# A change to a kernel

A Trainium2 kernel in raw Bass. Each change is traced through the code before it is run; then its result is given, and at the end why.

## The inputs

From the reference program:

~~~python
D_MODEL = 1024
BATCH = 1
SEQ = 1024
DEPTH = 2
DEC_BATCH = 1
DEC_SEQ = 512
PAST_LEN = 128
GRID_W = 64
NA_HEADS = 8
NA_HEAD_DIM = 64
NA_WIN_ROWS = 8
NA_WIN_COLS = 16
NA_W = NA_HEADS * NA_HEAD_DIM
CONV_CH = 512
CONV_WIDTH = 31
MLA_HEADS = 8
MLA_NOPE = 64
MLA_ROPE = 32
MLA_V = 64
Q_LORA = 256
KV_LORA = 128
ROPE_THETA = 10000.0
ATTN_BLOCK = 128
MLA_W = MLA_HEADS * MLA_V
FNET_GROUPS = 4
FNET_GROUP_DIM = 128
FNET_W = FNET_GROUPS * FNET_GROUP_DIM
PLE_DIM = 256
EPS = 1e-6
N_EVEN = (DEPTH + 1) // 2
N_ODD = DEPTH // 2
EVEN_SPLITS = (NA_W, NA_W, NA_W, NA_W, CONV_CH, CONV_CH, CONV_CH)
ODD_SPLITS = (Q_LORA, KV_LORA, MLA_ROPE, MLA_W, FNET_W, FNET_W)
EVEN_IN = sum(EVEN_SPLITS)
ODD_IN = sum(ODD_SPLITS)
kernel_name = "hybrid_natten_conformer_mla_fnet_encoder"
_drawn_inputs = setup_inputs
def setup_inputs(seed: int = 0) -> dict:
    key = jax.random.key(seed)
    ks = jax.random.split(key, 24)
    f32 = jnp.float32
    def nrm(k, shape, fan_in):
        return jax.random.normal(k, shape, f32) * (fan_in ** -0.5)
    def gain(k, shape):
        return 1.0 + 0.02 * jax.random.normal(k, shape, f32)
    return {
        "x_prompt": jax.random.normal(ks[0], (BATCH, SEQ, D_MODEL), f32),
        "x_sample": jax.random.normal(ks[1], (DEC_BATCH, DEC_SEQ, D_MODEL), f32),
        "p_prompt": jax.random.normal(ks[2], (DEPTH, BATCH, SEQ, PLE_DIM), f32),
        "p_sample": jax.random.normal(ks[3], (DEPTH, DEC_BATCH, DEC_SEQ, PLE_DIM), f32),
        "g_pre": gain(ks[4], (DEPTH, D_MODEL)),
        "g_post": gain(ks[5], (DEPTH, D_MODEL)),
        "w_ple": nrm(ks[6], (DEPTH, PLE_DIM, D_MODEL), PLE_DIM),
        "w_ple_gate": nrm(ks[7], (DEPTH, D_MODEL, D_MODEL), D_MODEL),
        "w_in_e": nrm(ks[8], (N_EVEN, D_MODEL, EVEN_IN), D_MODEL),
        "rpb": 0.1 * jax.random.normal(ks[9], (N_EVEN, NA_HEADS, 2 * NA_WIN_ROWS - 1, 2 * NA_WIN_COLS - 1), f32),
        "dw_w": nrm(ks[10], (N_EVEN, CONV_WIDTH, CONV_CH), CONV_WIDTH),
        "dw_b": 0.02 * jax.random.normal(ks[11], (N_EVEN, CONV_CH), f32),
        "cln_g": gain(ks[12], (N_EVEN, CONV_CH)),
        "cln_b": 0.02 * jax.random.normal(ks[13], (N_EVEN, CONV_CH), f32),
        "w_out_e": nrm(ks[14], (N_EVEN, NA_W + CONV_CH, D_MODEL), NA_W + CONV_CH),
        "w_in_o": nrm(ks[15], (N_ODD, D_MODEL, ODD_IN), D_MODEL),
        "q_norm_g": gain(ks[16], (N_ODD, Q_LORA)),
        "kv_norm_g": gain(ks[17], (N_ODD, KV_LORA)),
        "w_uq": nrm(ks[18], (N_ODD, Q_LORA, MLA_HEADS * (MLA_NOPE + MLA_ROPE)), Q_LORA),
        "w_ukv": nrm(ks[19], (N_ODD, KV_LORA, MLA_HEADS * (MLA_NOPE + MLA_V)), KV_LORA),
        "w_out_o": nrm(ks[20], (N_ODD, MLA_W + FNET_W, D_MODEL), MLA_W + FNET_W),
    }
def setup_inputs(seed=0):
    import zlib
    import numpy as np
    out = dict(_drawn_inputs(seed))
    spreads = {}
    factors = {'g_post': 2.951,
     'rpb': 3.265,
     'cln_g': 3.467,
     'cln_b': 3.714,
     'q_norm_g': 8.0,
     'kv_norm_g': 8.0}
    for name, (base, spread) in spreads.items():
        noise = np.random.default_rng([zlib.crc32(name.encode()), seed]).standard_normal(out[name].shape)
        drawn = base * np.exp(spread * noise) if base else spread * noise
        out[name] = __import__('jax').numpy.asarray(drawn.astype(out[name].dtype))
    for name, factor in factors.items():
        out[name] = (out[name] * factor).astype(out[name].dtype)
    return out
~~~

## The kernel

This version passes the check below. Parts that the changes do not touch are left out, as marked.

~~~python
import math
from contextlib import ExitStack
import concourse.bass as bass
from concourse import mybir
import numpy as np
F32 = mybir.dt.float32
F32R = mybir.dt.float32r
ALU = mybir.AluOpType
ACT = mybir.ActivationFunctionType
AX = mybir.AxisListType
P = 128
D = 1024
# ... lines 13 to 17 left out
HALF = 512
HEADS = 8
DH = 64
ROPE = 32
PLE = 256
GRID = 64
# ... lines 24 to 28 left out
QCOLS = PAIRCOLS // 4
# ... lines 30 to 38 left out
class Ctx:
# ... lines 40 to 54 left out
    def sem(self, name):
        s = self.nc.alloc_semaphore(name=name)
        self.sems.append(s)
        return s
# ... lines 59 to 83 left out
    def sb(self, name, shape, dt=F32):
        return self.stack.enter_context(self.nc.sbuf_tensor(name, shape, dt))
# ... lines 86 to 93 left out
    def sb(self, name, shape, dt=F32):
        off = -(-self.at // 32) * 32
        self.at = off + 4 * math.prod(shape[1:])
        return self.nc.alloc_sbuf_tensor_at(name, list(shape), dt, offset=off)
# ... lines 98 to 106 left out
def split_quarter(g, pool, n):
    pair = max(i for i in range(len(PAIRS)) if QBASE[i] <= n)
    off = (n - QBASE[pair]) * QCOLS
    hi = g.W[0][:, pair % 2, off:off + QCOLS]
    lo = g.W[1][:, pair % 2, off:off + QCOLS]
    raw = g.raw[:, n % 2, :]
    pool.wait_ge(g.raw_loaded[n % 2], 16 * (n // 2 + 1))
    pool.tensor_tensor(hi, raw, g.zero[:, 0:1].broadcast_to([P, QCOLS]), ALU.add).then_inc(g.w_hi, 1)
    pool.wait_ge(g.w_hi, n + 1)
    pool.tensor_tensor(lo, raw, hi.bitcast(F32), ALU.subtract).then_inc(g.w_ready, 1)
def high_quarter(g, act, n):
# ... lines 118 to 120 left out
    act.copy(g.W[0][:, pair % 2, off:off + QCOLS], g.raw[:, n % 2, :]).then_inc(g.w_hi, 1)
# ... lines 122 to 137 left out
def rms_scale(pool, g, ss, n, done, base):
    w = ss.shape[-1]
    pool.tensor_scalar(ss, ss, 1.0 / n, EPS, ALU.mult, ALU.add).then_inc(done, 1)
    pool.wait_ge(done, base + 1)
    pool.tensor_tensor(ss, ss, g.mhalf[:, 0:1].broadcast_to([P, w]), ALU.pow).then_inc(done, 1)
# ... lines 143 to 146 left out
def project(g, pe, name, fm, order, psum, unit0, free, done, banks=8, width=HALF, step=None):
    for j in range(12):
# ... lines 149 to 164 left out
        mm.then_inc(done, 1)
# ... lines 166 to 168 left out
def in_even(g, na, os):
    nc = g.nc
    names = ["u0", "u1", "q", "v", "k", "ga", "gb"]
    sb = g.region(g.after_rows).sb
# ... lines 173 to 189 left out
    squared, scaled, scaling, htr, h_hi, h_lo = [g.sem("ie_" + n) for n in ("squared", "scaled", "scaling", "htr", "h_hi", "h_lo")]
# ... lines 191 to 198 left out
    st = ExitStack()
    ps = st.enter_context(nc.psum_tensor("ie_ps", [P, 6, HALF], F32))
    ps_n = st.enter_context(nc.psum_tensor("ie_ps_n", [P, 2, HALF], F32))
# ... lines 202 to 211 left out
    for n in names:
        for j in range(12):
            kinds.append("tanh_u" if n[0] == "u" and j % 2 == 0 else "u" if n[0] == "u" else
                         "gate" if n[0] == "g" else "v" if n == "v" else "copy")
# ... lines 216 to 221 left out
    for kd in kinds:
        by_act.append(by_act[-1] + (kd in ("tanh_u", "copy", "v")))
        by_dve.append(by_dve[-1] + (kd not in ("tanh_u", "v")))
        slot.append(sum(x in ("copy", "gate") for x in kinds[:len(slot)]) if kd in ("copy", "gate") else None)
        hi_slot.append(sum(x in ("copy", "v") for x in kinds[:len(hi_slot)]) if kd in ("copy", "v") else None)
# ... lines 227 to 274 left out
    def _(sp):
# ... lines 276 to 296 left out
        for u, kd in enumerate(kinds):
# ... lines 298 to 310 left out
            if kd in ("copy", "gate"):
# ... lines 312 to 316 left out
                if kd == "copy":
# ... lines 318 to 325 left out
            if u == Y0 - 4:
# ... lines 327 to 332 left out
                for i in range(2):
                    sp.dma_start(cln[:, i], g.cln[i:i + 1, :].broadcast_to([P, HALF])).then_inc(cln_in, 16)
# ... lines 335 to 337 left out
    first = lambda part, n: w_at(g, names[0], part, n * QCOLS, QCOLS)
    @g.cur.gpsimd
    def _(pool):
        def mix(j):
# ... lines 342 to 345 left out
            pool.tensor_tensor(at, at, yb[j % 3], ALU.mult).then_inc(mixed, 1)
# ... lines 347 to 355 left out
        pool.wait_ge(scaled, 4)
        for n in range(4):
            pool.wait_ge(g.w_hi, n + 1)
            pool.tensor_tensor(first(1, n), first_raw(n), first(0, n).bitcast(F32), ALU.subtract).then_inc(g.w_ready, 1)
# ... lines 360 to 379 left out
    def _(act):
# ... lines 381 to 388 left out
        def first_high(n):
            act.wait_ge(w_in[n], 16)
            act.copy(first(0, n), first_raw(n)).then_inc(g.w_hi, 1)
        def rows_high(v):
            k, b = GROUPS[v]
            act.wait_ge(htr, v + 1)
            act.activation(g.XT[0][:, k, b * 512:(b + 1) * 512], turned_at(v), ACT.Copy, scale=gpre[:, k:k + 1]).then_inc(h_hi, 1)
# ... lines 396 to 404 left out
        for u, kd in enumerate(kinds):
# ... lines 406 to 416 left out
            if Y0 <= u < Y0 + NT:
# ... lines 418 to 421 left out
                act.activation(thy, yb[t % 3], ACT.Tanh, scale=2.0).then_inc(y_tanhed, 1)
# ... lines 423 to 425 left out
            if kd in ("tanh_u", "gate"):
# ... lines 427 to 429 left out
                w = act.activation(th[:, i % 2], ps[:, u % 6], ACT.Tanh, scale=0.5)
                w.then_inc(tanhed if kd == "gate" else ev_act, 1)
            else:
# ... lines 433 to 436 left out
                act.activation(by_tile(n, dst), from_rows(n, ps[:, u % 6]), ACT.Copy, scale=SCALE[n]).then_inc(ev_act, 1)
    @g.cur.vector
    def _(dve):
        def scale_rows(b):
            dve.wait_ge(scaling, 2 * (b + 1))
            for t in range(4 * b, 4 * b + 4):
                dve.tensor_scalar(x_at(t), x_at(t), ss[:, t:t + 1], None, ALU.mult).then_inc(scaled, 1)
        def rows_low(v):
            k, b = GROUPS[v]
            dve.wait_ge(h_hi, v + 1)
            dve.scalar_tensor_tensor(g.XT[1][:, k, b * 512:(b + 1) * 512], turned_at(v), gpre[:, k:k + 1],
                                     g.XT[0][:, k, b * 512:(b + 1) * 512].bitcast(F32), ALU.mult, ALU.subtract).then_inc(h_lo, 1)
# ... lines 449 to 456 left out
        def u_unit(u):
# ... lines 458 to 463 left out
            dve.scalar_tensor_tensor(ubuf[:, cc, UOFF[b]:UOFF[b] + 512], th[:, i % 2], 1.0, ps[:, u % 6],
                                     ALU.add, ALU.mult).then_inc(ev_dve, 1)
        def gate_unit(u):
# ... lines 467 to 471 left out
            dve.scalar_tensor_tensor(stage[:, s % 4], th[:, i % 2], 1.0, ps[:, u % 6],
                                     ALU.add, ALU.mult).then_inc(ev_dve, 1)
        def conv_step(cc, s):
            base = (TAPS + 1) * cc + s
            if s == 0:
# ... lines 477 to 482 left out
                dve.tensor_scalar(acc[:], ubuf[:, cc, 0:CW], wconv[:, cc, 0:1], None, ALU.mult).then_inc(taps, 1)
                return
            dve.wait_ge(taps, base)
            if s < TAPS:
                dve.scalar_tensor_tensor(acc[:], ubuf[:, cc, s:s + CW], wconv[:, cc, s:s + 1], acc[:],
                                         ALU.mult, ALU.add).then_inc(taps, 1)
            else:
                dve.tensor_scalar(ubuf[:, cc, 0:CW], acc[:], 0.5, wconv[:, cc, TAPS:TAPS + 1], ALU.mult, ALU.add).then_inc(taps, 1)
        def low_unit(u):
# ... lines 492 to 498 left out
            for at in parts:
                low = dve.scalar_tensor_tensor(dst[at], src[at], SCALE[n], high[at], ALU.mult, ALU.subtract)
            low.then_inc(ev_dve, 1)
        def normalised(t):
# ... lines 503 to 507 left out
            if t == 0:
                dve.wait_ge(cln_in, 32)
                dve.tensor_scalar(cln, cln, 0.25, None, ALU.mult).then_inc(cln_ready, 1)
# ... lines 511 to 514 left out
            dve.tensor_scalar(y, ps_n[:, t % 2], mv[:, t % 2, 0:1], mv[:, t % 2, 1:2], ALU.subtract, ALU.mult).then_inc(yrow, 1)
            dve.wait_ge(yrow, 3 * t + 1)
            dve.tensor_tensor(y, y, cln[:, 0], ALU.mult).then_inc(yrow, 1)
# ... lines 518 to 520 left out
            dve.scalar_tensor_tensor(y, thy, 1.0, y, ALU.add, ALU.mult).then_inc(urow, 1)
        for u, kd in enumerate(kinds):
# ... lines 523 to 535 left out
            elif kd == "copy":
# ... lines 537 to 540 left out
    def _(pe):
# ... lines 542 to 548 left out
        def turn_group(v):
            k, b = GROUPS[v]
            pe.wait_ge(scaled, 4 * (b + 1))
# ... lines 552 to 571 left out
    st.close()
NG = NT // 2
class Pipeline:
    CREDITS = {"scored": 0, "minned": 2, "exped": 0, "turned": 3, "hi": 0, "lo": 2, "weighed": NG + 1,
              "copied": 1, "back": 2, "inverted": 0, "normed": 1, "prepped": 1}
# ... lines 577 to 597 left out
def attention_tail(g, pl, ps_pv, ps_back, pv_sb, sums, rinv, fold, fold_in):
    def act_copy(act, h6, q):
        pl.wait(act, "weighed", h6 + q + 1)
        pl.wait(act, "back", h6 + q - 1)
        act.copy(pv_sb[:, q % 2], ps_pv[:, 0:256]).then_inc(pl["copied"], 1)
    def pe_back(pe, h6, q):
        pe.wait_ge(fold_in, 16)
        pl.wait(pe, "copied", h6 + q + 1)
        pl.wait(pe, "normed", h6 + q)
        for a in range(2):
            mm = pe.matmul(ps_back[:, a * DH:(a + 1) * DH], pv_sb[:, q % 2, a * P:(a + 1) * P], fold[:], start=True, stop=True)
        mm.then_inc(pl["back"], 1)
    def dve_invert(dve, h6, q):
        dve.reciprocal(rinv[:, q % 2], sums[:, q % NG]).then_inc(pl["inverted"], 1)
    def dve_norm(dve, h6, q, dst):
        pl.wait(dve, "back", h6 + q + 1)
        pl.wait(dve, "inverted", h6 + q + 1)
        dve.tensor_tensor(dst, ps_back[:, 0:P].rearrange("p (a d) -> p a d", a=2),
                          rinv[:, q % 2].rearrange("p (a o) -> p a o", o=1).broadcast_to([P, 2, DH]),
                          ALU.mult).then_inc(pl["normed"], 1)
# ... lines 618 to 621 left out
NA_U = 6
NA_TILE = [(2, cb) for cb in range(4)] + [(b, cb) for cb in range(4) for b in range(2)]
NA_QPOS = [4 * b + cb for b, cb in NA_TILE]
NA_KEYS = [3 if b < 2 else 2 for b, cb in NA_TILE]
NA_KEY0 = (0, 1, 4)
class EvenHeads:
    def __init__(self, g):
        self.g = g
        e = g.early
        self.xt = e[:, 0:1536].rearrange("p (a k) -> p a k", a=3)
        self.T = e[:, 1536:3840].rearrange("p (b a k) -> p b a k", b=2, a=3)
        self.v_raw = e[:, 3840:5376].rearrange("p (w d) -> p w d", d=DH)
        self.rowm = e[:, 5376:6144].rearrange("p (b k) -> p b k", b=2)
        self.K = g.W[0][:, 1, 0:TOK]
# ... lines 636 to 644 stand in the diff
    def load_first_rows(self, sp):
        self.load_rows(sp, 0)
        sp.dma_start(self.rowm.rearrange("p b k -> p (b k)"), self.g.c_rowm).then_inc(self.rowm_in, 16)
# ... lines 648 to 654 stand in the diff
        load_head(self.g, sp, 0, self.K, self.Q1, self.Q2, self.qk_in)
    def clear_first(self, dve, mm_done, used):
        dve.wait_ge(mm_done, used)
        for q in (self.Q2, self.odd_Q2):
            dve.memset(q.bitcast(F32), 0.0).then_inc(self.zeroed, 1)
    def first_table(self, pool):
        pool.wait_ge(self.xt_in, 16)
        pool.wait_ge(self.rowm_in, 16)
        for b in range(2):
            row_masked(pool, self.T[:, b], self.xt, self.rowm, b).then_inc(self.tabled, 1)
def load_head(g, sp, h, K, Q1, Q2, done):
    rows = lambda ap: ap[:, h * DH:(h + 1) * DH, :]
    sp.dma_start(K.bitcast(F32), rows(g.k).rearrange("a d t -> d a t")).then_inc(done, 16)
    sp.dma_start(Q1.bitcast(F32), rows(g.q)[0].rearrange("d (a t) -> d a t", a=1).broadcast_to([DH, 2, TOK])).then_inc(done, 16)
    sp.dma_start(Q2[0:P:2].bitcast(F32), rows(g.q)[1]).then_inc(done, 16)
def row_masked(pool, dst, xt, rowm, b):
    return pool.tensor_tensor(dst, xt[:, :, P * (1 - b):P * (4 - b)],
                              rowm[:, b].rearrange("p (a k) -> p a k", a=1).broadcast_to([P, 3, 384]), ALU.add)
def natten(g, even, rows, os):
    nc = g.nc
    with ExitStack() as st:
        region = g.region(g.base)
        sb = lambda name, shape, dt=F32: region.sb("na_" + name, shape, dt)
# ... lines 678 to 684 stand in the diff
        vraw = sb("v_raw", [P, 24, P])
# ... lines 686 to 708 stand in the diff
        def chunks(u):
            return 3 if prompt(u) else 2
        @g.block("natten").sync
        def _(sp):
            def load_qk(h):
                if h >= 2:
                    sp.wait_ge(scored, NA_T * (h - 1))
                load_head(g, sp, h, K[h % 2], Q1[h % 2], Q2[h % 2], qk_in[h % 2])
            def load_xt(h):
                if h >= 2:
                    sp.wait_ge(minned, NA_T * (h - 2) + 4)
                    sp.wait_ge(first_tabled if h == 2 else tabled, 2 if h == 2 else 2 * (h - 2))
                sp.dma_start(xt[h % 2].rearrange("p a k -> p (a k)"), g.xt3[h]).then_inc(xt_in[h % 2], 16)
            def load_v(hp):
                if hp >= 1:
                    sp.wait_ge(vsplit, 8 * hp)
                cols = slice(DH if hp == 0 else 0, P)
                for w in range(4):
                    sp.dma_start(vraw[:, 6 * w:6 * w + 6, cols],
                                 g.v.rearrange("c r b d -> (c r) b d")[4 * W0[w]:4 * W0[w] + P, :, hp * P:(hp + 1) * P][:, :, cols]).then_inc(v_in, 16)
            def store(hp):
                sp.wait_ge(normed, 2 * NA_U * (hp + 1))
                for b in range(NB):
                    sp.dma_start(g.attn[0].rearrange("(b r m c) d -> b c r m d", b=NB, r=8, m=4)[b, :, :, :, hp * P:(hp + 1) * P],
                                 out[:, hp % 2, 4 * b:4 * b + 4]).then_inc(attn_out[hp % 2], 16)
# ... lines 734 to 756 left out
            for i in range(2):
                sp.wait_ge(attn_out[i], 16 * NB * HEADS // 4)
        @g.cur.gpsimd
        def _(pool):
            def table(h):
                s = h % 2
                pool.wait_ge(xt_in[s], 16 * (h // 2 + 1))
# ... lines 764 to 767 left out
            def split_v(h):
                s = h % 2
                raw = vraw[:, :, s * DH:s * DH + DH] if h else even.v_raw
                if h == 0:
                    pool.wait_ge(even.v_in, 64)
                    pool.wait_ge(*projected)
                else:
                    pool.wait_ge(v_in, 64 * (h // 2 + 1))
                if h >= 2:
                    pool.wait_ge(weighed, NA_U * (h - 1))
                rows = lambda ap: ap.rearrange("p (w b) d -> p w b d", w=4)
                for i, (b0, b1) in enumerate(((4, 6), (0, 4))):
                    zeros = g.zero[:].rearrange("p (a b c) -> p a b c", a=1, b=1).broadcast_to([P, 4, b1 - b0, DH])
                    part = rows(V[:, s])[:, :, b0:b1]
# ... lines 782 to 793 left out
        def _(pe):
            def scores(j):
                h, i = j // NA_T, j % NA_T
                s, (b, cb), n = h % 2, NA_TILE[i], NA_KEYS[i]
                if i == 0:
                    pe.wait_ge(qk_in[s], QK_IN * (h // 2 + 1))
# ... lines 800 to 804 left out
                q = NA_QPOS[i] * P
# ... lines 806 to 808 left out
            def turn(j):
                u, a = j // 2, j % 2
                pe.wait_ge(exped, j + 1)
                if j == 0:
                    pe.wait_ge(*g.in_even_evicted(84))
                if a == 0 and u >= 2:
                    pe.wait_ge(lo, u - 1)
                for c in range(chunks(u)):
                    tr = pe.transpose(ps_t[:, u % 2, a, c * P:(c + 1) * P], S[:, j % 3, c * P:(c + 1) * P], g.ident[:])
# ... lines 818 to 857 stand in the diff
                    if 0 <= u - 1 < NPAIRS:
# ... lines 859 to 866 stand in the diff
                act.wait_ge(minned, j + 1)
                n = P * NA_KEYS[j % NA_T]
                act.activation(S[:, j % 3, 0:n], S[:, j % 3, 0:n], ACT.Exp, bias=mins[:, j % 3:j % 3 + 1], scale=-1.0,
                               accum_out=sums[:, j // 2 % NA_U, j % 2:j % 2 + 1]).then_inc(exped, 1)
            def high(u):
                act.wait_ge(turned, 2 * u + 2)
                if u >= 2:
# ... lines 874 to 884 stand in the diff
                        exp(2 * u + a)
# ... lines 886 to 892 stand in the diff
                h, i = j // NA_T, j % NA_T
                s, (b, cb), n = h % 2, NA_TILE[i], NA_KEYS[i]
                if i == 0:
                    dve.wait_ge(xt_in[s], 16 * (h // 2 + 1))
                if i == 4:
                    dve.wait_ge(first_tabled if h == 0 else tabled, 2 * max(h, 1))
                dve.wait_ge(scored, j + 1)
                dve.memset(tick[:, j % 3:j % 3 + 1], 0.0)
                tab = xt[s][:, COLTYPE[cb], P:3 * P] if b == 2 else T[s][:, b, COLTYPE[cb]]
                dve.tensor_tensor_reduce(S[:, j % 3, 0:P * n], ps_s[:, j % 2, 0:P * n], tab, -1.0, 3e38, ALU.add, ALU.min,
                                         mins[:, j % 3:j % 3 + 1]).then_inc(minned, 1)
            def low(u):
                dve.wait_ge(hi, u + 1)
# ... lines 906 to 933 stand in the diff
def rows_turned(pe, src, dst, ident, n):
    for k in range(n):
        tr = pe.transpose(dst[:, k * P:(k + 1) * P], src[:, k * P:(k + 1) * P], ident)
    return tr
class OutRows:
    def __init__(self, g, l):
        self.g, self.l = g, l
        region = g.region(OP_ROWS)
        self.inb = region.sb(f"op{l}_in", [P, 2, 4, HALF])
        self.end = region.at
        before = len(g.sems)
        sem = lambda n: g.sem(f"op{l}_{n}")
        self.rows_in = [sem("rows_in0"), sem("rows_in1")]
        self.side_in = [sem(f"side_in{i}") for i in range(4)]
        self.hi, self.lo = sem("hi"), sem("lo")
        self.sems = g.sems[before:]
        self.first = g.region(g.base + 4 * HALF).sb(f"op{l}_first", [P, 2, TOK]) if l else None
# ... lines 951 to 960 left out
    def load_first(self, sp):
        if self.l == 0:
            for done in self.g.in_even_stored:
                sp.wait_ge(*done)
# ... lines 965 to 971 left out
    def block(self, a):
        return self.first[:, a, 0:D].rearrange("p (c t) -> p c t", c=2)
    def first_high(self, act):
        act.wait_ge(self.side_in[0], 32)
        for a in range(2):
            act.copy(self.g.XT[0][:, 2 * a:2 * a + 2, 0:HALF], self.block(a)).then_inc(self.hi, 2)
# ... lines 978 to 982 left out
class Ple:
    def __init__(self, g, l):
# ... lines 985 to 992 left out
        first = [at(pre + "w_ple_hi0", [P, 2 * HALF], F32R), at(pre + "w_ple_lo0", [P, 2 * HALF], F32R)]
        self.p_raw = at(pre + "p_raw", [P, 2, PLE])
        self.w = [first, second]
        sem = lambda n: g.sem(pre + n)
        self.w_in, self.w_split = sem("pw_in"), sem("pw_split")
        self.p_in, self.p_split, self.mm = [sem("pp_in0"), sem("pp_in1")], sem("pp_split"), sem("ple_mm")
# ... lines 999 to 1006 left out
    def split_weights(self, pool, c):
        hi, lo = self.w[c]
        pool.wait_ge(self.w_in, 16 * (c + 1))
        pool.tensor_tensor(hi[:], self.w_raw[:], self.g.zero[:, 0:1].broadcast_to([P, 2 * HALF]), ALU.add).then_inc(self.w_split, 1)
        pool.wait_ge(self.w_split, 2 * c + 1)
        pool.tensor_tensor(lo[:], self.w_raw[:], hi[:].bitcast(F32), ALU.subtract).then_inc(self.w_split, 1)
    def split_rows(self, pool, u):
        hi, lo = [x[:, u % 2] for x in self.p]
# ... lines 1015 to 1017 left out
        pool.tensor_tensor(hi, self.p_raw[:, u % 2], self.g.zero[:, 0:1].broadcast_to([P, PLE]), ALU.add).then_inc(self.p_split, 1)
# ... lines 1019 to 1023 left out
def out_proj(g, l, rows, ple):
# ... lines 1025 to 1027 left out
    with ExitStack() as st:
        inb, rows_in, side_in, hi, lo = rows.inb, rows.rows_in, rows.side_in, rows.hi, rows.lo
        mix = g.region(rows.end).sb(pre + "mix", [P, 2, HALF])
        region = g.region(rows.end + 8 * D)
        sb = lambda name, shape, dt=F32: region.sb(pre + name, shape, dt)
# ... lines 1033 to 1036 left out
        ps = st.enter_context(nc.psum_tensor(pre + "ps", [P, 8, HALF], F32))
        sem = lambda n: g.sem(pre + n)
# ... lines 1039 to 1063 left out
        def split_hi(act, t):
            act.wait_ge(turned, TURNS + t + 1)
            act.copy(g.XT[0][:, :, t * P:(t + 1) * P], full_at(t).rearrange("p (k c) -> p k c", c=P)).then_inc(hi, 1)
# ... lines 1067 to 1069 left out
        def _(sp):
# ... lines 1071 to 1086 left out
            for i in range(NT + lag):
# ... lines 1088 to 1091 left out
                if i == 3:
                    sp.dma_start(gpost[:], g.g_post[l:l + 1, :].broadcast_to([P, D])).then_inc(gpost_in, 16)
# ... lines 1094 to 1127 left out
        def _(pool):
            def mix_a(t):
# ... lines 1130 to 1133 left out
                pool.tensor_tensor(mix[:, s], inb[:, s, 0], inb[:, s, 1], ALU.mult).then_inc(mixed, 1)
# ... lines 1135 to 1152 left out
        def _(act):
            def half_hi(kind, t):
# ... lines 1155 to 1161 left out
                act.copy(g.XT[0][:, k0:k0 + 4, t * P:(t + 1) * P], src.rearrange("p (k c) -> p k c", c=P)).then_inc(hi, 1)
            def evict(t):
# ... lines 1164 to 1167 left out
                act.copy(ost[:, t % 2], src).then_inc(staged, 1)
# ... lines 1169 to 1189 left out
        def _(dve):
# ... lines 1191 to 1204 left out
            for step in range(NT + 2):
                if step < NT:
# ... lines 1207 to 1214 left out
                    dve.scalar_tensor_tensor(x1[:, HALF:D], product_at(NT + t), r, gpost[:, HALF:D], ALU.mult, ALU.mult).then_inc(x1_rows, 1)
                    dve.scalar_tensor_tensor(x1[:, 0:HALF], orl[:, s], r, gpost[:, 0:HALF], ALU.mult, ALU.mult).then_inc(x1_rows, 1)
# ... lines 1217 to 1273 left out
def gate(g, l, ple, od, os, spent):
# ... lines 1275 to 1277 left out
    with ExitStack() as st:
        region = g.region(OP_ROWS)
        sb = lambda name, shape, dt=F32: region.sb(pre + name, shape, dt)
# ... lines 1281 to 1287 left out
        ps_p = st.enter_context(nc.psum_tensor(pre + "ps_p", [P, 2, HALF], F32))
        ps = st.enter_context(nc.psum_tensor(pre + "ps", [P, 2, HALF], F32))
        ps_t = st.enter_context(nc.psum_tensor(pre + "ps_t", [P, 2, D], F32))
        sem = lambda n: g.sem(pre + n)
        rows_in, gpre_in, x2a_in = [sem(f"rows_in{i}") for i in range(3)], sem("gpre_in"), [sem("x2a_in0"), sem("x2a_in1")]
        mm_done, tanhed, x2_rows, squared, pooled = sem("mm"), sem("tanhed"), sem("x2_rows"), sem("squared"), sem("pooled")
        stored = [sem(f"stored{i}") for i in range(3)]
        h_rows, turned, copied = sem("h_rows"), sem("turned"), sem("copied")
        U = 2 * NT
        g.h_copied, g.h_turned, g.gate_mm = (copied, NT), (turned, NT), (mm_done, U)
        g.x2_out = [(s, 16 * U // 3) for s in stored]
        g.gate_banks = [(tanhed, U - 1), (x2_rows, 2 * (U - 2) + 1), (tanhed, U), (x2_rows, 2 * (U - 1) + 1)]
        def copy_h(act, t):
            act.wait_ge(turned, t + 1)
            act.copy(od.rows[:, :, t * P:(t + 1) * P], ps_t[:, t % 2].rearrange("p (k c) -> p k c", c=P)).then_inc(copied, 1)
        def turn_h(pe, v):
            pe.wait_ge(h_rows, 2 * (v + 1))
            if v >= 2:
                pe.wait_ge(copied, v - 1)
# ... lines 1307 to 1309 left out
        def _(sp):
            first = list(quarters(f"gate{l}_b"))
            nxt = list(quarters("o7_0")) if l == 0 else []
            sp.wait_ge(*g.rows_split)
            if l == 0:
                sp.dma_start(gpre[:], g.g_pre_row.broadcast_to([P, D])).then_inc(gpre_in, 16)
# ... lines 1316 to 1330 left out
            for u in range(U):
                if u + 2 < U:
                    load(u + 2)
                if u < 4:
                    load_quarter(g, sp, first.pop(0))
# ... lines 1336 to 1385 left out
        def _(act):
            for done in g.x1_out:
                act.wait_ge(*done)
            for u in range(U + 3):
                if u == 1:
                    g.split_x1(act, NT - 1)
                if u < U:
# ... lines 1393 to 1397 left out
                    act.activation(th[:, u % 2], ps[:, u % 2], ACT.Tanh, scale=0.5).then_inc(tanhed, 1)
# ... lines 1399 to 1405 left out
                if 0 <= u - U + 4 < FIRST_ENTRIES:
# ... lines 1407 to 1410 left out
                    act.wait_ge(copied, e + 1)
                    od.high(act, e)
        @g.cur.vector
        def _(dve):
            def h_row(t):
# ... lines 1416 to 1422 left out
                dve.scalar_tensor_tensor(h[:, t % 2, 0:HALF], h[:, t % 2, 0:HALF], r, gpre[:, 0:HALF], ALU.mult, ALU.mult).then_inc(h_rows, 1)
                dve.scalar_tensor_tensor(h[:, t % 2, HALF:D], x2[:, u % 3], r, gpre[:, HALF:D], ALU.mult, ALU.mult).then_inc(h_rows, 1)
            for u in range(U + 3):
                if u < U:
# ... lines 1427 to 1434 left out
                    dve.scalar_tensor_tensor(x2[:, s], th[:, u % 2], 1.0, ps_p[:, u % 2], ALU.add, ALU.mult).then_inc(x2_rows, 1)
                    dve.wait_ge(x2_rows, 2 * u + 1)
                    dve.scalar_tensor_tensor(x2[:, s], x2[:, s], 0.5, x1[:, s], ALU.mult, ALU.add).then_inc(x2_rows, 1)
# ... lines 1438 to 1496 left out
HTOK = HT * P
# ... lines 1498 to 1502 left out
class Latents:
    def __init__(self, g):
        self.L = [g.region(g.base + 30720 * i).sb(f"la_{n}_part", [P, 3, TOK], F32R) for i, n in enumerate(("hi", "lo"))]
        self.kr = g.region(g.base + 151552).sb("la_kr", [P, 3, P])
        self.done = g.sem("la_done")
class OddRows:
    def __init__(self, g):
# ... lines 1510 to 1514 left out
        self.S = {"S2": at(73728, "s2", 4, HTOK), "S4": at(86016, "s4", 4, HTOK), "S3": at(98304, "s3", 4, HTOK)}
# ... lines 1516 to 1518 left out
        self.first = at(139264, "first", FIRST_ENTRIES, 2, 4, P, dt=F32R)
        self.v = at(139264, "v", 4 * HTOK)
        self.latg, self.ss, self.tmp = at(153088, "gain", 3), at(153120, "ss", NT, 2), at(153216, "tmp", 2, ROPE)
        sem = lambda n: g.nc.alloc_semaphore(name="io_" + n)
        self.hi, self.lo, self.mm = sem("hi"), sem("lo"), sem("mm")
# ... lines 1524 to 1532 left out
    def part(self, p, e):
        return self.first[:, e, p] if e < FIRST_ENTRIES else self.M[:, p, :, e % HT * P:(e % HT + 1) * P]
# ... lines 1535 to 1541 left out
    def high(self, act, e):
        if self.slot_used(e):
            act.wait_ge(self.mm, self.slot_used(e))
        act.copy(self.part(0, e), self.source(e)).then_inc(self.hi, 1)
# ... lines 1546 to 1589 left out
def in_odd(g, od):
# ... lines 1591 to 1593 left out
    st = ExitStack()
    stage, th, rope, ss, tmp, latg = od.stage, od.th, od.rope, od.ss, od.tmp, od.latg
    la = Latents(g)
    ps = st.enter_context(nc.psum_tensor("io_ps", [P, 6, HALF], F32))
    ps_t = st.enter_context(nc.psum_tensor("io_ps_t", [P, 2, HALF], F32))
    junk = ps_t[:, 0]
    sem = lambda n: g.sem("io_" + n)
    copied, taken, tanhed, gated, squared, pooled, latent_ops = (
        sem("copied"), sem("taken"), sem("tanhed"), sem("gated"), sem("squared"), sem("pooled"), sem("latent_ops"))
    consts_in, turned, hi, kr_copied = sem("consts_in"), sem("turned"), sem("lat_hi"), sem("kr_copied")
    sums = {n: sem("sum_" + n) for n in ("S1", "S2", "S3", "S4")}
    kr_stored, lat_in, stored = [sem(f"kr_stored{i}") for i in range(3)], [sem(f"lat_in{i}") for i in range(4)], [sem(f"stored{i}") for i in range(4)]
    lo, mm_done = la.done, od.mm
# ... lines 1607 to 1639 left out
    def dest(o):
# ... lines 1641 to 1647 left out
        t0 = half * HTOK + 512 * chunk
        return (g.gate_d if name[2] == "2" else g.f)[c, :, t0:t0 + cols.stop - cols.start]
# ... lines 1650 to 1725 left out
    def _(pool):
# ... lines 1727 to 1736 left out
        for N in range(ODD_UNITS):
            group, i, j, _ = unit(N)
            if N == block_unit(4):
                pool.wait_ge(mm_done, N)
                pool.wait_ge(copied, HT)
# ... lines 1742 to 1753 left out
    def _(act):
        def squares(o):
            t = lat_tile(o)
            for i, (a, b) in enumerate(((0, NQ), (NQ, R0))):
# ... lines 1758 to 1760 left out
                act.activation(junk[:, a:b], stage[:, o % 4, a:b], ACT.Square, scale=(b - a) ** -0.5,
                               accum_out=ss[:, t, i:i + 1]).then_inc(squared, 1)
        def tanh(o):
# ... lines 1764 to 1766 left out
            act.activation(th[:, i % 2, 0:x.shape[-1]], x, ACT.Tanh, scale=0.5).then_inc(tanhed, 1)
        def high(t):
            act.wait_ge(turned, t + 1)
            act.wait_ge(od.lo, ODD_G1 + (1 if t < HT else 5) * HT)
            for k in range(3):
                act.activation(la.L[0][:, k, t * P:(t + 1) * P], ps_t[:, t % 2, k * P:(k + 1) * P], ACT.Copy,
                               scale=latg[:, k:k + 1]).then_inc(hi, 1)
        def wait_entry(e):
            if e < ODD_G1:
# ... lines 1776 to 1778 left out
                else:
                    act.wait_ge(sums["S2" if name == "A22" else name], j + 1)
        for N in range(ODD_UNITS + 1):
# ... lines 1782 to 1794 left out
            def entries():
                for e in entries_at.get(N, ()):
                    if e == FIRST_ENTRIES:
                        act.wait_ge(*g.h_turned)
                        for done in g.x2_out:
                            act.wait_ge(*done)
# ... lines 1801 to 1814 left out
            if unit(N)[1] == 0:
                act.wait_ge(mm_done, N + 1)
                act.copy(od.u[:, unit(N)[3]], product(N)).then_inc(copied, 1)
# ... lines 1818 to 1820 left out
    def _(dve):
        def sum_s3(j):
            dve.wait_ge(g.h_copied[0], HT + j + 1)
            dve.tensor_tensor(od.block("S3", j), od.block("A11", j), od.block("A21", j), ALU.subtract).then_inc(sums["S3"], 1)
        def sum_s2(j):
            dve.wait_ge(sums["S3"], j + 1)
            dve.tensor_tensor(od.block("S2", j), od.block("A22", j), od.block("S3", j), ALU.subtract).then_inc(sums["S2"], 1)
        def sum_s1(j):
            dve.wait_ge(sums["S3"], j + 1)
            dve.tensor_tensor(od.block("S1", j), od.block("A21", j), od.block("A22", j), ALU.add).then_inc(sums["S1"], 1)
        def sum_s4(j):
            dve.wait_ge(sums["S2"], j + 1)
            dve.tensor_tensor(od.block("S4", j), od.block("A12", j), od.block("S2", j), ALU.subtract).then_inc(sums["S4"], 1)
        def consume(N):
# ... lines 1835 to 1843 left out
            if i == 1:
                dve.wait_ge(copied, HT * (group > 0) + x + 1)
# ... lines 1846 to 1858 left out
        def latent(o):
# ... lines 1860 to 1865 left out
            dve.tensor_tensor(tmp[:, 0], x[:, R0:R0 + ROPE], rope[:, t, 0:ROPE], ALU.mult).then_inc(latent_ops, 1)
            dve.tensor_tensor(tmp[:, 1], x[:, R0 + ROPE:R0 + 2 * ROPE], rope[:, t, ROPE:], ALU.mult).then_inc(latent_ops, 1)
            dve.wait_ge(pooled, 2 * (t + 1))
            dve.tensor_scalar(x[:, 0:NQ], x[:, 0:NQ], ss[:, t, 0:1], None, ALU.mult).then_inc(latent_ops, 1)
            dve.tensor_scalar(x[:, NQ:R0], x[:, NQ:R0], ss[:, t, 1:2], None, ALU.mult).then_inc(latent_ops, 1)
            dve.wait_ge(latent_ops, LAT * t + 2)
            dve.tensor_tensor(x[:, R0 + DH:LATS], tmp[:, 0], tmp[:, 1], ALU.add).then_inc(latent_ops, 1)
        def low(t):
            at = lambda part, k: la.L[part][:, k, t * P:(t + 1) * P]
            dve.wait_ge(hi, 3 * (t + 1))
            for k in range(3):
                dve.scalar_tensor_tensor(at(1, k), ps_t[:, t % 2, k * P:(k + 1) * P], latg[:, k:k + 1], at(0, k).bitcast(F32),
                                         ALU.mult, ALU.subtract).then_inc(lo, 1)
# ... lines 1879 to 1881 left out
        for N in range(ODD_UNITS + 2):
# ... lines 1883 to 1889 left out
            if N >= 1:
                for o in outs_of(N - 1) if N - 1 < ODD_UNITS else ():
                    if is_gate(o):
                        i, x = gate_number(o), at_stage(o)
                        dve.wait_ge(tanhed, i + 1)
                        dve.scalar_tensor_tensor(x, th[:, i % 2, 0:x.shape[-1]], 1.0, x, ALU.add, ALU.mult).then_inc(gated, 1)
# ... lines 1896 to 1962 left out
        sb = lambda name, shape, dt=F32: region.sb("ml_" + name, shape, dt)
# ... lines 1964 to 1967 left out
        self.V = sb("v", [P, 2, NT, P], F32R)
# ... lines 1969 to 1988 left out
def latent_fnet(g, la, ml):
    nc = g.nc
    st = ExitStack()
# ... lines 1992 to 2007 left out
    S = g.region(ml.end - 4 * TOK).sb("fn_s", [P, TOK])
# ... lines 2009 to 2014 left out
    sem = lambda n: g.sem("la_" + n)
    scale_in, mm_done, by_act, by_dve, stored = sem("scale_in"), sem("mm"), sem("by_act"), sem("by_dve"), [sem(f"stored{i}") for i in range(NS)]
    sem = lambda n: g.sem("fn_" + n)
# ... lines 2018 to 2024 left out
    SEQ = [(0, SEQS[0]), (SEQS[0], SEQS[1])]
# ... lines 2026 to 2088 left out
        for done in g.fnet_out:
# ... lines 2090 to 2098 left out
    def _(dve):
        def fold(c):
# ... lines 2101 to 2120 left out
        def unfold(c, i):
            t0, n = SEQ[i]
# ... lines 2123 to 2130 left out
        def mix(c, i):
            t0, n = SEQ[i]
# ... lines 2133 to 2166 left out
    def _(act):
# ... lines 2168 to 2179 left out
        def middle(c, i):
            t0, n = SEQ[i]
# ... lines 2182 to 2194 left out
        for i, (kind, n) in enumerate(groups):
# ... lines 2196 to 2200 left out
            if kind != "q":
                if i >= NS:
                    act.wait_ge(stored[i % NS], 16 * (i // NS))
                for j in range(3):
                    u = 3 * i + j
                    act.wait_ge(mm_done, u + 1)
                    act.activation(stage[i % NS][:, j * 512:(j + 1) * 512], ps[:, u % 4], ACT.Copy,
                                   scale=0.5 if kind == "v" else 1.0).then_inc(by_act, 1)
# ... lines 2209 to 2223 left out
    def _(pe):
# ... lines 2225 to 2242 left out
        def tokens(c, i, e):
            t0, n = SEQ[i]
# ... lines 2245 to 2251 left out
            dst, done = ((ps_a, a_mm), (ps_b, b_mm))[e]
# ... lines 2253 to 2323 left out
def mla(g, ml, bl, wb):
    nc = g.nc
    with ExitStack() as st:
        region = g.region(ml.end)
        sb = lambda name, shape, dt=F32: region.sb("mla_" + name, shape, dt)
        S = sb("s", [P, 2, 2 * HALF])
        PT = [sb("pt_hi", [P, 2, 8, 256], F32R), sb("pt_lo", [P, 2, 8, 256], F32R)]
        pv_sb = sb("pv", [P, 2, 256])
        out = sb("out", [P, NT, HALF])
        mins = sb("min", [P, 3])
        sums, rinv = sb("sums", [P, NG, 2]), sb("rinv", [P, 2, 2])
        ps_s = st.enter_context(nc.psum_tensor("mla_ps_s", [P, 2, 2 * HALF], F32))
        ps_t = st.enter_context(nc.psum_tensor("mla_ps_t", [P, 2, HALF], F32))
        ps_pv = st.enter_context(nc.psum_tensor("mla_ps_pv", [P, HALF], F32))
        ps_back = st.enter_context(nc.psum_tensor("mla_ps_back", [P, HALF], F32))
        fold, fold_in = sb("fold", [P, DH]), g.sem("mla_fold_in")
# ... lines 2340 to 2523 left out
        sem = lambda n: g.sem("bl_" + n)
        self.side_in, self.main_copied, self.copied = [sem("side_in0"), sem("side_in1")], sem("main_copied"), sem("copied")
        self.hi, self.lo, self.mm = sem("hi"), sem("lo"), sem("mm")
        self.sums = {n: sem("sum_" + n) for n in ("S1", "S2", "S3", "S4")}
# ... lines 2528 to 2591 left out
        sem = lambda n: g.sem("wb_" + n)
        self.raw_in, self.summed, self.hi, self.lo = sem("raw_in"), sem("summed"), sem("hi"), sem("lo")
# ... lines 2594 to 2645 left out
    def at(self, w, part, k=None):
# ... lines 2647 to 2663 left out
        sem = lambda n: g.sem("og_" + n)
# ... lines 2665 to 3011 left out
def build(nc, io, phases=99):
    with ExitStack() as stack:
# ... lines 3014 to 3017 left out
        g.c_ident, g.c_fold, g.c_rowm, g.c_rope_k, g.c_qscale, g.c_dft_ch, g.c_alt = (
            io["c_" + n] for n in ("ident", "fold", "rowm", "rope_k", "qscale", "dft_ch", "alt"))
# ... lines 3020 to 3042 left out
        def even_layer():
            even, os = EvenHeads(g), OddSums(g)
# ... lines 3045 to 3062 left out
def lay_out(inputs):
    f = {k: np.ascontiguousarray(np.asarray(v)) for k, v in inputs.items()}
    chunks = lambda w: w.reshape(-1, P, w.shape[-1]).transpose(1, 0, 2).reshape(P, -1)
# ... lines 3066 to 3108 left out
    for ct, cb in ((0, 0), (1, 1), (2, 3)):
        col = cb * 16 + qc
        first = np.clip(col - 8, 0, GRID - 16)
# ... lines 3112 to 3120 left out
    for b in range(2):
        first = np.clip(8 * b + qr - 4, 0, 8)
# ... lines 3123 to 3149 left out
~~~

## The check

Each version is built for the chip and then run in the instruction-level simulator with its race detector on. The run must end, and the outputs must be finite and agree with the reference within bounds. A version can fail by a data race, a semaphore race, a deadlock, NaN or inf, wrong values, a read of memory that it has not written, or a refusal by the build. The simulator fills memory that was never written with NaN and refuses most reads of bytes that still belong to an earlier tile.

## Change 1, to the kernel above

~~~diff
--- before.py
+++ after.py
@@ -636,9 +636,8 @@
         self.Q1 = g.W[0][:, 1, TOK:2 * TOK]
         self.Q2 = g.W[1][:, 1, 0:TOK]
         self.odd_Q2 = g.W[1][:, 1, PAIRCOLS - TOK:PAIRCOLS]
-        self.fold = e[:, 6144:6144 + DH]
         sem = lambda n: g.sem("na_" + n)
-        self.qk_in, self.xt_in, self.v_in, self.rowm_in, self.fold_in = sem("qk_in0"), sem("xt_in0"), sem("v_in0"), sem("rowm_in"), sem("fold_in")
+        self.qk_in, self.xt_in, self.v_in, self.rowm_in = sem("qk_in0"), sem("xt_in0"), sem("v_in0"), sem("rowm_in")
         self.zeroed, self.tabled = sem("zeroed0"), sem("tabled0")
     def load_rows(self, sp, h):
         sp.dma_start(self.xt.rearrange("p a k -> p (a k)"), self.g.xt3[h]).then_inc(self.xt_in, 16)
@@ -648,7 +647,6 @@
         for w in range(4):
             sp.dma_start(self.v_raw[:, 6 * w:6 * w + 6],
                          self.g.v.rearrange("c r b d -> (c r) b d")[4 * W0[w]:4 * W0[w] + P, :, 0:DH]).then_inc(self.v_in, 16)
-        sp.dma_start(self.fold, self.g.c_fold).then_inc(self.fold_in, 16)
     def load_first_heads(self, sp, mm_done, used):
         sp.wait_ge(mm_done, used)
         sp.wait_ge(self.zeroed, 2)
@@ -678,7 +676,6 @@
         rowm = even.rowm
         xt = [even.xt, sb("xt", [P, 3, 512])[:]]
         T = [even.T, sb("table", [P, 2, 3, 384])[:]]
-        fold = even.fold
         Q1 = [even.Q1, sb("q_hi", [P, TOK], F32R)[:]]
         Q2 = [even.Q2, even.odd_Q2]
         K = [even.K, sb("k", [P, TOK], F32R)[:]]
@@ -686,23 +683,23 @@
         V = sb("v", [P, 2, 24, P], F32R)
         S = sb("s", [P, 3, 384])
         PT = [sb("pt_hi", [P, 2, 6, P], F32R), sb("pt_lo", [P, 2, 6, P], F32R)]
-        pv_sb = sb("pv", [P, 2, 256])
+        pv_lo = sb("pv_lo", [P, 2, 2, DH])
         out = sb("out", [P, 2, NT, P])
         mins, tick = sb("min", [P, 3]), sb("tick", [P, 3])
         sums, rinv = sb("sums", [P, NA_U, 2]), sb("rinv", [P, 2, 2])
         ps_s = st.enter_context(nc.psum_tensor("na_ps_s", [P, 2, HALF], F32))
         ps_t = st.enter_context(nc.psum_tensor("na_ps_t", [P, 2, 2, HALF], F32))
-        ps_pv = st.enter_context(nc.psum_tensor("na_ps_pv", [P, HALF], F32))
-        ps_back = st.enter_context(nc.psum_tensor("na_ps_back", [P, HALF], F32))
+        ps_pv = st.enter_context(nc.psum_tensor("na_ps_pv", [P, 2, HALF], F32))
         sem = lambda n: g.sem("na_" + n)
         qk_in, xt_in = [even.qk_in, sem("qk_in1")], [even.xt_in, sem("xt_in1")]
         QK_IN = 16 * 3
-        v_in, fold_in, attn_out = sem("v_in"), even.fold_in, [sem("attn_out0"), sem("attn_out1")]
+        v_in, attn_out = sem("v_in"), [sem("attn_out0"), sem("attn_out1")]
         tabled, vsplit = sem("tabled"), sem("vsplit")
         first_tabled = even.tabled
         projected = g.in_even_mm(84)
         scored, minned, exped, turned = sem("scored"), sem("minned"), sem("exped"), sem("turned")
-        hi, lo, weighed, copied, back, inverted, normed = [sem(n) for n in ("hi", "lo", "weighed", "copied", "back", "inverted", "normed")]
+        hi, lo, weighed, scaled, inverted, normed = [sem(n) for n in ("hi", "lo", "weighed", "scaled", "inverted", "normed")]
+        weighted = lambda u, a, part: ps_pv[:, u % 2, a * P + part * DH:a * P + (part + 1) * DH]
         NTILES, NPAIRS = HEADS * NA_T, HEADS * NA_U
         def prompt(u):
             return u % NA_U >= 2
@@ -818,40 +815,22 @@
                 tr.then_inc(turned, 1)
             def weigh(u):
                 h, i = u // NA_U, u % NA_U
-                v = lambda cw, rb: V[:, h % 2, 6 * cw + rb]
                 pe.wait_ge(lo, u + 1)
-                cw = i - 2
                 if i in (0, 2):
                     pe.wait_ge(vsplit, 4 * h + 2 + i)
-                if u >= 1:
-                    pe.wait_ge(copied, u)
+                if u >= 2:
+                    pe.wait_ge(normed, u - 1)
                 else:
                     pe.wait_ge(*g.in_even_normed)
-                if prompt(u):
-                    both = ps_pv[:, 0:256].rearrange("p (a q) -> p a q", a=2)
+                n = chunks(u)
+                for a in range(2):
+                    first = 6 * (i - 2) + a if prompt(u) else 6 * (2 * i + a) + 4
                     for part in range(2):
-                        for rb in (1, 2):
-                            pe.matmul(both, v(cw, rb), PT[part][:, u % 2, rb:rb + 3:2], start=part == 0 and rb == 1, stop=part == 1 and rb == 2)
-                    for part in range(2):
-                        pe.matmul(ps_pv[:, 0:P], v(cw, 0), PT[part][:, u % 2, 0], start=False, stop=False, skip_group_check=True)
-                        mm = pe.matmul(ps_pv[:, P:2 * P], v(cw, 3), PT[part][:, u % 2, 5], start=False, stop=part == 1, skip_group_check=True)
-                else:
-                    for a in range(2):
-                        for part in range(2):
-                            for c in range(2):
-                                mm = pe.matmul(ps_pv[:, a * P:(a + 1) * P], v(2 * i + a, 4 + c), PT[part][:, u % 2, 2 * a + c],
-                                               start=a + part + c == 0, stop=part + c == 2, skip_group_check=True)
+                        for c in range(n):
+                            mm = pe.matmul(ps_pv[:, u % 2, a * P:(a + 1) * P], PT[part][:, u % 2, a * n + c], V[:, h % 2, first + c],
+                                           start=part + c == 0, stop=part == 1 and c == n - 1)
                 mm.then_inc(weighed, 1)
-            def turn_back(u):
-                pe.wait_ge(copied, u + 1)
-                if u == 0:
-                    pe.wait_ge(fold_in, 16)
-                else:
-                    pe.wait_ge(normed, u)
-                for a in range(2):
-                    mm = pe.matmul(ps_back[:, a * DH:(a + 1) * DH], pv_sb[:, u % 2, a * P:(a + 1) * P], fold[:], start=True, stop=True)
-                mm.then_inc(back, 1)
-            for u in range(NPAIRS + 4):
+            for u in range(NPAIRS + 3):
                 for a in range(2):
                     if u < NPAIRS:
                         scores(2 * u + a)
@@ -859,8 +838,6 @@
                         turn(2 * (u - 1) + a)
                 if 0 <= u - 3 < NPAIRS:
                     weigh(u - 3)
-                if u >= 4:
-                    turn_back(u - 4)
         @g.cur.scalar
         def _(act):
             def exp(j):
@@ -874,11 +851,14 @@
                     act.wait_ge(weighed, u - 1)
                 n = chunks(u) * P
                 act.copy(PT[0][:, u % 2, 0:2 * chunks(u)].rearrange("p (a c) k -> p a (c k)", a=2), ps_t[:, u % 2, :, 0:n]).then_inc(hi, 1)
-            def copy(u):
+            def scale_low(u):
                 act.wait_ge(weighed, u + 1)
+                act.wait_ge(inverted, u + 1)
                 if u >= 2:
-                    act.wait_ge(back, u - 1)
-                act.copy(pv_sb[:, u % 2], ps_pv[:, 0:256]).then_inc(copied, 1)
+                    act.wait_ge(normed, u - 1)
+                for a in range(2):
+                    done = act.activation(pv_lo[:, u % 2, a], weighted(u, a, 1), ACT.Copy, scale=rinv[:, u % 2, a:a + 1])
+                done.then_inc(scaled, 1)
             for u in range(NPAIRS + 3):
                 for a in range(2):
                     if u < NPAIRS:
@@ -886,7 +866,7 @@
                 if 0 <= u - 1 < NPAIRS:
                     high(u - 1)
                 if u >= 3:
-                    copy(u - 3)
+                    scale_low(u - 3)
         @g.cur.vector
         def _(dve):
             def minimum(j):
@@ -906,28 +886,29 @@
                 n = chunks(u) * P
                 at = lambda part: PT[part][:, u % 2, 0:2 * chunks(u)].rearrange("p (a c) k -> p a (c k)", a=2)
                 dve.tensor_tensor(at(1), ps_t[:, u % 2, :, 0:n], at(0).bitcast(F32), ALU.subtract).then_inc(lo, 1)
+            def invert(u):
+                dve.wait_ge(exped, 2 * u + 2)
+                dve.reciprocal(rinv[:, u % 2], sums[:, u % NA_U]).then_inc(inverted, 1)
             def norm(u):
                 h, i = u // NA_U, u % NA_U
                 hp = h // 2
-                dve.reciprocal(rinv[:, u % 2], sums[:, u % NA_U]).then_inc(inverted, 1)
-                dve.wait_ge(back, u + 1)
-                dve.wait_ge(inverted, u + 1)
+                dve.wait_ge(scaled, u + 1)
                 if hp >= 2 and h % 2 == 0 and i == 0:
                     dve.wait_ge(attn_out[hp % 2], 16 * NB * (hp // 2))
                 if u == 0:
                     for done in g.in_even_stored:
                         dve.wait_ge(*done)
-                t0, t1 = NA_QPOS[2 * i], NA_QPOS[2 * i + 1]
-                dve.tensor_tensor(out[:, hp % 2, t0:t1 + 1:t1 - t0, h % 2 * DH:h % 2 * DH + DH],
-                                  ps_back[:, 0:P].rearrange("p (a d) -> p a d", a=2),
-                                  rinv[:, u % 2].rearrange("p (a o) -> p a o", o=1).broadcast_to([P, 2, DH]),
-                                  ALU.mult).then_inc(normed, 1)
+                for a in range(2):
+                    done = dve.scalar_tensor_tensor(out[:, hp % 2, NA_QPOS[2 * i + a], h % 2 * DH:h % 2 * DH + DH], weighted(u, a, 0),
+                                                    rinv[:, u % 2, a:a + 1], pv_lo[:, u % 2, a], ALU.mult, ALU.add)
+                done.then_inc(normed, 1)
             for u in range(NPAIRS + 4):
                 for a in range(2):
                     if u < NPAIRS:
                         minimum(2 * u + a)
                 if 0 <= u - 2 < NPAIRS:
                     low(u - 2)
+                    invert(u - 2)
                 if u >= 4:
                     norm(u - 4)
         g.end()
~~~

### Trace

1. The hunks in order.
 - EvenHeads: drops `self.fold` and `fold_in`, and the fold load after the v_raw loads.
 - natten setup: `fold` is gone. `pv_sb` [P,2,256] becomes `pv_lo` [P,2,2,64]. `ps_pv` grows to 2 banks and `ps_back` goes. Semaphores `copied` and `back` become `scaled`. `weighted(u,a,part)` is new.
 - PE: `weigh` swaps its operands (PT stationary, V moving) and waits on `normed`. `turn_back` goes, and the loop is NPAIRS + 3.
 - ACT: `copy` becomes `scale_low`, which reads `rinv` and `ps_pv` and writes `pv_lo`.
 - DVE: `reciprocal` moves out of `norm` into `invert`, called at u - 2. `norm` becomes two scalar_tensor_tensor reading `ps_pv`, `rinv` and `pv_lo`.

2. Removed names. `fold`, `fold_in`, `copied` and `back` of natten have no printed reader left. `attention_tail` takes its own fold, which mla allocates as `sb("fold", ...)`. SBUF shrinks by 256 words per partition in natten. PSUM is ps_s 2 + ps_t 4 + ps_pv 2 = 8 banks, as before (2 + 4 + 1 + 1).

3. Does the swapped matmul pair keys with the right V block? Prompt, old: PT 0,1,2 with V 0,1,2 for a=0, and PT 3,4,5 with V 1,2,3 for a=1. New: `first = 6*(i-2)+a`, n = 3, so PT a*3+c pairs with V a+c: the same pairs. Sample, old: PT 2a+c with V 6*(2i+a)+4+c. New is identical. Output is [queries, 128 V columns]. The hi and lo halves of V sit in columns 0:64 and 64:128, by the old fold of two 64-row halves, and `weighted` takes exactly those. The sum of halves times rinv is the wanted value.

4. Accumulation flags. Group a=0 starts at part+c == 0 and ends at part 1, c = n-1, before a=1 starts. The Trainium skill's PSUM page says a first_mm clears the bits over the whole bank but not the data, so a=0's finished sums survive a=1's start. Matmuls complete in program order, so one increment on the last is enough.

5. PSUM reuse. weigh(0) and weigh(1) both wait `g.in_even_normed`, so both new banks get that guard; the value inside the tuple is left out. weigh(2) waits `normed` 1, that is norm(0). norm(0) waited `scaled` 1, so both readers of bank slot 0 are finished. norm(u) on DVE and scale_low(u+1) on ACT use different banks. norm(u) against scale_low(u) is ordered by `scaled`. No collision appears.

6. `pv_lo` slot u%2: scale_low(2) waits `normed` 1 before overwriting what norm(0) read. norm(u) waits `scaled` u+1 before reading. The two ACT writes carry one increment on the last; the queue is strict FIFO. That slot is guarded.

7. `rinv` slot u%2. Writer: `dve.reciprocal(rinv[:, u % 2], sums[:, u % NA_U])` in invert(u), after `dve.wait_ge(exped, 2 * u + 2)`. Readers: scale_low(u) on ACT and norm(u) on DVE. Read-after-write: scale_low waits `inverted` u+1, and norm waits `scaled` u+1, which follows it. What keeps invert(u) from overwriting while readers of u-2 remain?
 DVE loop:
 - step 2: low(0), invert(0) writes slot 0.
 - step 3: low(1), invert(1) writes slot 1.
 - step 4: minimum(8), minimum(9), low(2), invert(2) writes slot 0, then norm(0) reads slot 0.
 - step 5: invert(3) writes slot 1, then norm(1) reads slot 1.
 So in program order norm(0) uses the reciprocals of pair 2. The low half may use pair 0's and the high half uses pair 2's. In the middle, step 24 runs invert(22) before norm(20), both slot 0. At the end, step 49 runs invert(47) before norm(45); norm(46) and norm(47) alone see their own reciprocals.

8. Is ACT's read of the slot ordered against invert(2)? ACT step 3: exp(6), exp(7), high(2), scale_low(0). DVE at step 4 waits: low(2) needs `hi` 3, from high(2), issued just before scale_low(0); invert(2) needs `exped` 6, from exp(5), earlier still. Neither covers scale_low(0).

9. Could minimum(8) or minimum(9) cover it indirectly? They wait `scored` 9 and 10, from PE step 4. PE by then has passed weigh(0) (step 3), turn(4), turn(5), and turn(6) inside step 4. turn(6) waits `exped` 7, exp(6) on ACT step 3, which precedes scale_low(0). The lines inside `scores` at 800 to 804 are left out. The minima they could require are finished by DVE itself, and the S slot of tile 9 (9 % 3 = 0) was last used by tile 6, whose exp also precedes scale_low(0). `scaled` is awaited only in norm(u), and norm(0) comes after invert(2). PE waits neither `scaled` nor a `normed` value before weigh(2) at step 5. No printed path puts scale_low(0) before invert(2).

10. Is the overlap real in time? scale_low(0) waits `weighed` 1 and then runs two ACTIVATEs, while DVE is released by `hi` 3 to run low(2) and the reciprocal. Either order is possible: ACT reads [P,1] columns of slot 0 while DVE writes them. That is a write after read across engines with nothing between. It recurs for each u from 2 to 47.

11. Deadlock? norm(u) needs scale_low(u) at ACT step u+3, which needs weigh(u) at PE step u+3, which needs norm(u-2) at DVE step u+2. Each refers to an earlier or equal step and DVE's norm comes at step u+4. The exp at ACT step u+3 needs minned from DVE step u+3, which is free to go. PE's last weigh is u = 47 at step 50, within NPAIRS + 3. No cycle. `store` counts 12 per head pair, and normed still rises once per pair.

12. Operands. scalar_tensor_tensor takes one PSUM tensor, one SBUF tensor and an SBUF [P,1] scalar, so at most one tensor input is in PSUM. The ACT scale as a [P,1] pointer is also allowed. The moving width is 128. No refusal follows from these.

13. Weighing. Two faults share one cause, the two-slot `rinv` written two pairs ahead. Program order alone gives the high half the wrong reciprocals for 46 of 48 pairs, which would end as wrong values. Before any output is compared, the unordered ACT read in scale_low(0) against the DVE write in invert(2) is met, at the third pair, and the race detector is on. The forecast is a data race on `rinv`, with wrong values behind it.

Verdict before the run: it fails with a data race (chance of passing: 3 in 100).

### Result

The version failed with a data race.

~~~text
RaceCondition: Single-core race (core 0)
WRITE(na_rinv_4114) without proper synchronization with prior op READ(na_rinv_4114) which is Activation instruction #160, but this WRITE is only synchronized with Activation instructions through #159.
Prior Instruction I-5680 : ACT Activation wait:S[na_inverted]>=1 out=[dt.float32@na_pv_lo_4109_set:[[256, 128], [1, 64]]] in=[dt.float32@na_ps_pv_set+64:[[1024, 128], [1, 64]], 0, dt.float32@na_rinv_4114_set:[[4, 128], [1, 1]], 0] func=ActivationFunctionType.Copy 
Current Instruction I-6272 : DVE Reciprocal wait:S[na_exped]>=6 out=[dt.float32@na_rinv_4114_set:[[4, 128], [1, 2]]] in=[dt.float32@na_sums_4113_set+4:[[12, 128], [1, 2]]]  update:S[na_inverted]++1
~~~

## Trying a fix

Steps 7 to 10 found it: I-6272, the DVE reciprocal of pair 2, rewrites `na_rinv_4114` slot 0 while I-5680, Activation #160, `scale_low(0)`, is unordered and `norm(0)` has yet to read. Three slots make `norm(u - 3)` precede `invert(u)`, covering both readers.

~~~diff
--- before.py
+++ after.py
@@ -687,5 +687,5 @@
         out = sb("out", [P, 2, NT, P])
         mins, tick = sb("min", [P, 3]), sb("tick", [P, 3])
-        sums, rinv = sb("sums", [P, NA_U, 2]), sb("rinv", [P, 2, 2])
+        sums, rinv = sb("sums", [P, NA_U, 2]), sb("rinv", [P, 3, 2])
         ps_s = st.enter_context(nc.psum_tensor("na_ps_s", [P, 2, HALF], F32))
         ps_t = st.enter_context(nc.psum_tensor("na_ps_t", [P, 2, 2, HALF], F32))
@@ -858,5 +858,5 @@
                     act.wait_ge(normed, u - 1)
                 for a in range(2):
-                    done = act.activation(pv_lo[:, u % 2, a], weighted(u, a, 1), ACT.Copy, scale=rinv[:, u % 2, a:a + 1])
+                    done = act.activation(pv_lo[:, u % 2, a], weighted(u, a, 1), ACT.Copy, scale=rinv[:, u % 3, a:a + 1])
                 done.then_inc(scaled, 1)
             for u in range(NPAIRS + 3):
@@ -889,5 +889,5 @@
             def invert(u):
                 dve.wait_ge(exped, 2 * u + 2)
-                dve.reciprocal(rinv[:, u % 2], sums[:, u % NA_U]).then_inc(inverted, 1)
+                dve.reciprocal(rinv[:, u % 3], sums[:, u % NA_U]).then_inc(inverted, 1)
             def norm(u):
                 h, i = u // NA_U, u % NA_U
@@ -901,5 +901,5 @@
                 for a in range(2):
                     done = dve.scalar_tensor_tensor(out[:, hp % 2, NA_QPOS[2 * i + a], h % 2 * DH:h % 2 * DH + DH], weighted(u, a, 0),
-                                                    rinv[:, u % 2, a:a + 1], pv_lo[:, u % 2, a], ALU.mult, ALU.add)
+                                                    rinv[:, u % 3, a:a + 1], pv_lo[:, u % 2, a], ALU.mult, ALU.add)
                 done.then_inc(normed, 1)
             for u in range(NPAIRS + 4):
~~~

`invert(3)` at DVE step 5 is the first reuse of a slot, after `norm(0)` at step 4 waited `scaled` 1, so both readers of pair 0 are covered and `norm(u)` finds its own reciprocals. `rinv` grows from 16 to 24 bytes per partition, less than `pv_lo` saves. No wait is added, so no new deadlock arises. The remaining risk is a second fault behind the race, perhaps in the PSUM groups or left-out lines; a pass is likely. Chance of passing: 87 in 100.

The patched version failed with a data race.

~~~text
RaceCondition: Single-core race (core 0)
WRITE(na_rinv_4114) without proper synchronization with prior op READ(na_rinv_4114) which is DVE instruction #387, but this WRITE is only synchronized with DVE instructions through #385.
Prior Instruction I-6278 : DVE TensorScalarPtr wait:S[ie_stored3]>=192 out=[dt.float32@na_out_4110_set+1024:[[3072, 128], [1, 64]]] in=[dt.float32@na_ps_pv_set:[[1024, 128], [1, 64]], dt.float32@na_rinv_4114_set:[[6, 128], [1, 1]], dt.float32@na_pv_lo_4109_set:[[256, 128], [1, 64]]] op0=AluOpType.mult reverse0=False op1=AluOpType.add reverse1=False apply_transpose=False is_tensor_scalar_addr=False is_scalar_tensor_tensor=True is_tensor_tensor_scan=False negate_second_output=False 
[cut]
~~~

### A second try, on top of the first

The first fault is gone, but the patch fell short: it left the reuse of a slot within DVE to program order. The message names a read of `na_rinv_4114` at slot 0, DVE #387, I-6278, which is the a = 0 product of `norm(0)`; the write is covered only through DVE #385. The current instruction is cut, but by the code it is the reciprocal of `invert(3)` at step 5, the next writer of slot 0. It waits only `exped` 8, and no wait before it counts the increment of `norm(0)`. Before change 1 the `back` and `copied` chain gave that cover. A repair can supply `normed` u - 2 before `invert(u)` from u = 3 on. That increment sits on the a = 1 product, behind #387, so both products are counted.

~~~diff
--- before.py
+++ after.py
@@ -889,4 +889,6 @@
             def invert(u):
                 dve.wait_ge(exped, 2 * u + 2)
+                if u >= 3:
+                    dve.wait_ge(normed, u - 2)
                 dve.reciprocal(rinv[:, u % 3], sums[:, u % NA_U]).then_inc(inverted, 1)
             def norm(u):
~~~

`norm(u - 3)` is issued at DVE step u + 1 and `invert(u)` at step u + 2, so the new wait is always for an increment already on its way and cannot deadlock. It covers both products, and through `scaled` also the ACT reads. `pv_lo` and `ps_pv` are already reused only behind `normed`, and `sums` behind `minned`. The rest of the head loop and the output values remain untested, including any handover in left-out lines. Chance of passing: 87 in 100.

The patched version passed the check.

The pass confirms that three slots and `normed` u - 2 together cure both orderings, and that the outputs agree; on a chip the patched version was not run. `rinv` takes two more words per partition, and the low/high split stays. The second cause says "the `back` and `copied` chain gave that cover". It was `back` and `normed`: `norm(u - 1)` waited `back` u, and `turn_back(u - 1)` had waited `normed` u - 1.

## Why change 1 failed

Engines are ordered by semaphores alone, as the skill's overview page says, so a slot may be written again only behind waits that, directly or through a chain, place the write after every reader on another engine. Before the change the reciprocal stood inside `norm` and only DVE read `rinv`.

The second fault's rule comes from the second message: the check does not take program order on DVE as ordering a write after a scalar operand's read. The second try's wait supplies it. Both instructions of that pair stand in one in-order queue, read first, with other instructions between them. No run here shows that a chip would meet this second fault, so there the wait may only satisfy the check.

A chip has the first unordered pair on two independent engines, so `scale_low` could take another pair's reciprocals.

The trace in hindsight. Steps 7, 8 and 9 decide the case, and they hold. The result settles the doubt that step 9 left over the unprinted lines of `scores`. Step 3's reading of the V halves rests on the fold's contents and on lines of `split_v` that are left out; the outputs of the patched version bear it out.

The trace weighed DVE's own reads only for their values. The first try showed that for the check their order also needs a wait, even where the slot is no longer overwritten early.

The wrong values that step 7 foresaw, `norm` taking pair u + 2's reciprocals, were not seen in a run. For 46 of 48 pairs the write does stand first in program order, but no semaphore joined `invert(2)` to `norm(0)`, so on a chip that read could also be stale. The patched version does not have it: `invert(u)` and `norm(u - 2)` use different slots of three.

To carry over. When a change moves a write earlier in a software pipeline or gives the buffer a reader on another engine, count how many pairs ahead the write runs against the number of slots, and find the wait that orders each old reader, on the writer's own engine too, before the slot is written again.
